# A change to a kernel

A Trainium2 kernel in raw Bass. Each change is traced through the code before it is run; then its result is given, and at the end why.

## The inputs

From the reference program:

~~~python
D_MODEL = 1024
BATCH = 1
SEQ = 512
DEPTH = 2
DEC_BATCH = 1
DEC_SEQ = 32
PAST_LEN = 256
CHUNK = 64
D_MIX = D_MODEL
D_POOL = D_MIX // 4
POOL_WINDOWS = (2, 4, 8, 16)
POOL_GROUP = D_POOL // len(POOL_WINDOWS)
POOL_HIST = max(POOL_WINDOWS) - 1
D_CONF = (D_MIX - D_POOL) // 2
CONF_WIDTH = 31
D_SC = D_MIX - D_POOL - D_CONF
SC_WIDTH = 3
D_IN = D_POOL + 2 * D_CONF + 3 * D_SC
PEER_HEADS = 8
PEER_NKEYS = 128
PEER_EXPERTS = PEER_NKEYS * PEER_NKEYS
PEER_TOPK = 16
PEER_DKEY = 128
PEER_DHALF = PEER_DKEY // 2
PEER_BLOCK = 128
EPS = 1e-6
kernel_name = 'hybrid_pool_conformer_shortconv_peer_step'
_drawn_inputs = setup_inputs
def setup_inputs(seed: int = 0) -> dict:
    key = jax.random.key(seed)
    ks = jax.random.split(key, 24)
    def nrm(k, shape, scale):
        return jax.random.normal(k, shape, jnp.float32) * scale
    return {
        'x_prompt': nrm(ks[0], (BATCH, SEQ, D_MODEL), 1.0),
        'x_sample': nrm(ks[1], (DEC_BATCH, DEC_SEQ, D_MODEL), 1.0),
        'state_pool': nrm(ks[2], (DEPTH, DEC_BATCH, POOL_HIST, D_POOL), 1.0),
        'state_dwconv': nrm(ks[3], (DEPTH, DEC_BATCH, CONF_WIDTH - 1, D_CONF), 0.5),
        'state_shortconv': nrm(ks[4], (DEPTH, DEC_BATCH, SC_WIDTH - 1, D_SC), 1.0),
        'g_mix': 1.0 + nrm(ks[5], (DEPTH, D_MODEL), 0.02),
        'w_in': nrm(ks[6], (DEPTH, D_MODEL, D_IN), D_MODEL ** -0.5),
        'w_pool': nrm(ks[7], (DEPTH, len(POOL_WINDOWS), POOL_GROUP, POOL_GROUP), POOL_GROUP ** -0.5),
        'pool_scale': 1.0 + nrm(ks[8], (DEPTH, D_POOL), 0.02),
        'w_dw': nrm(ks[9], (DEPTH, CONF_WIDTH, D_CONF), CONF_WIDTH ** -0.5),
        'b_dw': nrm(ks[10], (DEPTH, D_CONF), 0.02),
        'ln_g': 1.0 + nrm(ks[11], (DEPTH, D_CONF), 0.02),
        'ln_b': nrm(ks[12], (DEPTH, D_CONF), 0.02),
        'w_sc': nrm(ks[13], (DEPTH, SC_WIDTH, D_SC), SC_WIDTH ** -0.5),
        'w_out': nrm(ks[14], (DEPTH, D_MIX, D_MODEL), D_MIX ** -0.5),
        'g_ffn': 1.0 + nrm(ks[15], (DEPTH, D_MODEL), 0.02),
        'w_q': nrm(ks[16], (DEPTH, D_MODEL, PEER_HEADS * PEER_DKEY), D_MODEL ** -0.5),
        'sub_keys': nrm(ks[17], (DEPTH, PEER_HEADS, 2, PEER_NKEYS, PEER_DHALF), PEER_DHALF ** -0.5),
        'expert_u': nrm(ks[18], (DEPTH, PEER_EXPERTS, D_MODEL), D_MODEL ** -0.5),
        'expert_v': nrm(ks[19], (DEPTH, PEER_EXPERTS, D_MODEL), PEER_HEADS ** -0.5),
        'g_final': 1.0 + nrm(ks[20], (D_MODEL,), 0.02),
    }
def setup_inputs(seed=0):
    import zlib
    import numpy as np
    out = dict(_drawn_inputs(seed))
    spreads = {}
    factors = {'ln_b': 2.804, 'g_final': 2.953}
    for name, (base, spread) in spreads.items():
        noise = np.random.default_rng([zlib.crc32(name.encode()), seed]).standard_normal(out[name].shape)
        drawn = base * np.exp(spread * noise) if base else spread * noise
        out[name] = __import__('jax').numpy.asarray(drawn.astype(out[name].dtype))
    for name, factor in factors.items():
        out[name] = (out[name] * factor).astype(out[name].dtype)
    return out
~~~

## The kernel

This version passes the check below. Parts that the changes do not touch are left out, as marked.

~~~python
import math
from contextlib import ExitStack
import concourse.bass as bass
from concourse import mybir
ALU = mybir.AluOpType
ACT = mybir.ActivationFunctionType
AX = mybir.AxisListType
F32 = mybir.dt.float32
U32 = mybir.dt.uint32
I32 = mybir.dt.int32
# ... lines 11 to 37 stand in the diff
    DP, DC, DSC = A["state_pool"].shape[3], A["state_dwconv"].shape[3], A["state_shortconv"].shape[3]
    HP, HC, HS = A["state_pool"].shape[2], A["state_dwconv"].shape[2], A["state_shortconv"].shape[2]
    NE = A["expert_u"].shape[1]
    HEADS, NK, DH = A["sub_keys"].shape[1], A["sub_keys"].shape[3], A["sub_keys"].shape[4]
    TOPK = 16
    KPICK = HEADS * TOPK
# ... lines 44 to 48 left out
    ITEMS = len(ORDER)
    COPIES = P // LS
    SPICK = KPICK // COPIES
# ... lines 52 to 54 left out
    def layer(m):
        return ORDER[m][0]
    def is_sample(m):
        return ORDER[m][1] == TILES - 1
    def first_tile(m):
        return ORDER[m][1] == 0
    def width(m):
        return LS if is_sample(m) else P
    def loads(m):
        return COPIES if is_sample(m) else 1
    def outputs_state(m):
        return ORDER[m][1] >= TILES - 2
    def state_count(m):
        return sum(outputs_state(i) for i in range(m + 1))
    def samples(m):
        return sum(is_sample(i) for i in range(m + 1))
    def above(m):
        return ORDER.index((layer(m) - 1, ORDER[m][1]))
    def share(weight, t0, t1, lo, hi, tick):
        if not t0 <= tick < t1:
            return range(0)
        whole = sum(weight[t0:t1])
        return range(*(lo + math.floor((hi - lo) * sum(weight[t0:t]) / whole + 1e-9) for t in (tick, tick + 1)))
# ... lines 78 to 84 stand in the diff
        both = [((i + 0.5) / len(part), p, key) for p, part in enumerate((some, others)) for i, key in enumerate(part)]
        return [key for _, _, key in sorted(both)]
    FETCHES = [key for n in range(ITEMS + 1) for tick in range(TICKS) for key in merged(u_at(n, tick), v_at(n, tick))]
    AT = {key: i for i, key in enumerate(FETCHES)}
    assert len(AT) == sum(picks(v) + width(v) for v in range(ITEMS))
    def landed(engine, key):
        engine.wait_ge(s_row[AT[key] % RING], 16 * (AT[key] // RING + 1))
    def done(engine, key):
        engine.wait_ge(s_free[AT[key] % RING], AT[key] // RING + 1)
    def last_u(n):
        return "u", n, picks(n) - 1
    def last_v(v):
        return "v", v, width(v) - 1
    def place(v, i):
        return (0, i) if is_sample(v) else (i % 4, i // 4)
    GROUPS = [(v, g) for v in range(ITEMS) for g in range(width(v) // GROUP)]
    def groups_at(n, tick):
# ... lines 102 to 111 stand in the diff
        return [(i, v) for i, (what, v, _, at) in enumerate(X_PLAN) if at == (n, tick) and what != "norm"]
    def norms_at(n, tick):
        return [(i, v) for i, (what, v, _, at) in enumerate(X_PLAN) if at == (n, tick) and what != "sum"]
    SUMS = [v for what, v, _, _ in X_PLAN if what != "norm"]
    NORMS = [v for what, v, _, _ in X_PLAN if what != "sum"]
    assert SUMS == list(range(ITEMS))
    def stored(v):
        return 16 * (X_PLAN.index(next(x for x in X_PLAN if x[0] == "sum" and x[1] == v)) + 1)
    eu = A["expert_u"].rearrange("l e d -> (l e) d")
    ev = A["expert_v"].rearrange("l e d -> (l e) d")
    with ExitStack() as ctx:
        def sb(name, shape, dt=F32):
            return ctx.enter_context(nc.sbuf_tensor(name, shape, dt))
# ... lines 125 to 129 left out
        w_out = sb("w_out_sb", [P, DC8, D])
        w_q = sb("w_q_sb", [P, DC8, D])
        keys = sb("keys", [P, HEADS, NK])
        rows = sb("rows", [P, RING, D])
        xb = sb("x_mix", [P, D])
        x_out = sb("x_out", [P, D])
        hT = sb("hT", [P, DC8, P])
        yT = sb("yT", [P, DC8, P])
        qT = yT
        work = sb("work", [P, 2048])
        zbuf = sb("zbuf", [P, CC, HC + P])
# ... lines 141 to 151 stand in the diff
        ident = sb("ident", [P, P])
        ones = sb("ones", [P, P])
        iota_i = sb("iota_i", [P, TOPK], I32)
        iota_f = sb("iota_f", [P, TOPK])
        w_pool = sb("w_pool_sb", [P, DEPTH, CP, P])
        chan = sb("chan", [P, DEPTH, CC, HC + 1 + 3 + HS + 1])
        gain = sb("gain", [P, DEPTH, 2 * DC8 + CP])
        stat = sb("stat", [P, 16])
        hsum = sb("hsum", [P, HEADS])
        rcnt = sb("rcnt", [P, CP, TOPK])
        eps = sb("eps", [P, 1])
# ... lines 163 to 175 left out
        cand = work[:, 0:512].rearrange("p (h a b) -> p h a b", h=2, a=TOPK)
        left = work[:, 512:1024]
        onehot = [work[:, o:o + 512].rearrange("p (h s m) -> p h s m", h=2, s=TOPK) for o in (0, 512)]
        tv = work[:, 1408:1472].rearrange("p (h q k) -> p h q k", h=2, q=2)
        ti = work[:, 1472:1536].bitcast(U32).rearrange("p (h q k) -> p h q k", h=2, q=2)
        tif = work[:, 1536:1600].rearrange("p (h q k) -> p h q k", h=2, q=2)
        bj = work[:, 1600:1632].bitcast(U32).rearrange("p (h k) -> p h k", h=2)
        ab = work[:, 1632:1696].bitcast(U32).rearrange("p (q h k) -> p q h k", q=2, h=2)
        abf = work[:, 1696:1760].rearrange("p (q h k) -> p q h k", q=2, h=2)
# ... lines 185 to 191 stand in the diff
        p_sh, p_sb = tri(psA[:, 0:384]), tri(psA[:, 384:768])
        p_sc01, p_sc2 = tri(psA[:, 768:1024]), tri(psB[:, 0:128])
        p_mean, p_var = psB[:, 128:256], psB[:, 256:384]
        p_ya = tri(psB[:, 512:768])
        TAPS = HC // CONV_TICKS + 1
        def taps_of(tick):
            return range(TAPS * (tick - CONV), min(TAPS * (tick - CONV + 1), HC + 1))
        STATE_CHUNKS = [(ubuf, c, HP) for c in range(CP)] + [(zbuf, c, HC) for c in range(CC)] + \
                       [(mbuf, c, HS) for c in range(CS)]
# ... lines 201 to 235 left out
        s_mean = sem("ln_sum")
# ... lines 237 to 244 left out
        s_yp = sem("yT_pool_set")
        s_yb = sem("yT_conf_set")
        s_yc = sem("yT_short_set")
# ... lines 248 to 268 left out
        s_free = [sem(f"row_done_{j}") for j in range(RING)]
        s_gelu = sem("gelu_done")
        s_coef = sem("coefficients_made")
        s_cturn = sem("coefficients_turned")
        s_cT = sem("turned_coefficients_kept")
# ... lines 274 to 279 left out
        dve_step = sem("dve_step")
# ... lines 281 to 296 left out
        def _(sp):
# ... lines 298 to 336 left out
            def load_states(m):
                l = layer(m)
# ... lines 339 to 342 left out
            def store_states(m):
                l, o = layer(m), "sample" if is_sample(m) else "prompt"
                sp.wait_ge(s_nsc, state_count(m))
                sp.dma_start(O["new_pool_" + o][l, 0], upper[0:HP, 0:DP]).then_inc(s_nso, 16)
                sp.dma_start(O["new_dwconv_" + o][l, 0], upper[0:HC, DP:DP + DC]).then_inc(s_nso, 16)
                sp.dma_start(O["new_shortconv_" + o][l, 0], upper[0:HS, DP + DC:D]).then_inc(s_nso, 16)
# ... lines 349 to 360 stand in the diff
                    load_x(m + 1)
            def edges(n, tick):
                for i, v in loads_at(n, tick):
# ... lines 364 to 368 left out
                    sp.dma_start(x_out[0:width(v), :], x_mid[rows_of(v), :]).then_inc(s_xo, 16)
                for i, v in sums_at(n, tick):
                    if X_PLAN[i][0] == "sum":
                        sp.wait_ge(s_yend, v + 1)
                        sp.dma_start(x_mid[rows_of(v), :], x_out[0:width(v), :]).then_inc(s_xost, 16)
                for i, v in norms_at(n, tick):
                    sp.wait_ge(s_fin, NORMS.index(v) + 1)
                    k = ORDER[v][1]
                    dst = O["y_sample"][0] if is_sample(v) else O["y_prompt"][0, k * P:(k + 1) * P, :]
                    sp.dma_start(dst, x_out[0:width(v), :]).then_inc(s_xost, 16)
# ... lines 379 to 392 left out
                if (n, tick) == (ITEMS - 1, 1):
                    sp.wait_ge(s_xst, 16 * ITEMS)
                    sp.wait_ge(s_xn2, ITEMS)
# ... lines 396 to 411 left out
            sp.wait_ge(s_xost, 16 * len(X_PLAN))
            sp.wait_ge(s_nso, 48 * state_count(ITEMS - 1))
            sp.wait_ge(s_xst, 16 * ITEMS)
        @block.gpsimd
        def _(pool):
            nc.gpsimd.memset(w_pool[:, :, :, :], 0.0).then_inc(s_wpz, 1)
            nc.gpsimd.memset(ident[:, :], 0.0).then_inc(s_const, 1)
            nc.gpsimd.iota(iota_i[:, :], pattern=[[1, TOPK]], base=0, channel_multiplier=0).then_inc(s_const, 1)
            pool.wait_ge(s_const, 2)
            nc.gpsimd.affine_select(out=ident[:, :], in_=ident[:, :], compare_op=ALU.not_equal, fill=1.0,
                                    base=0, pattern=[[-1, P]], channel_multiplier=1).then_inc(s_const, 1)
            for at, (kind, m, i) in enumerate(FETCHES):
                j = at % RING
                if kind == "u":
                    if is_sample(m) and i == 0:
                        pool.wait_ge(s_ids, 4 * m + 4)
                    elif i % SPICK == 0:
                        pool.wait_ge(s_ids, 4 * m + i // SPICK + 1)
                    table, index = eu, ids[:, m % 2, i:i + 1]
                else:
# ... lines 432 to 438 stand in the diff
                                             in_offset=bass.IndirectOffsetOnAxis(ap=index, axis=0))\
                    .then_inc(s_row[j], 16)
        @block.scalar
        def _(act):
            steps = [0]
            def step(ins):
                ins.then_inc(act_step, 1)
                steps[0] += 1
            def settle():
                act.wait_ge(act_step, steps[0])
            def rms_std(src, junk, out, n, done):
                step(nc.scalar.activation(junk, src, ACT.Square, accum_out=stat[0:n, out:out + 1]))
                settle()
                nc.scalar.activation(stat[0:n, out + 1:out + 2], stat[0:n, out:out + 1], ACT.Sqrt,
                                     bias=eps[0:n, :], scale=1.0 / D).then_inc(done, 1)
            def norm_rows(m, col, inverted, done):
                act.wait_ge(inverted, m + 1)
                nc.scalar.activation(xn, xb[:, :], ACT.Copy, scale=stat[:, col + 1:col + 2]).then_inc(done, 1)
            def keep_keys():
                act.wait_ge(s_ktT, 1)
                nc.scalar.copy(keys[:, :, :].rearrange("p h n -> p (h n)"), acc[:, :]).then_inc(s_kset, 1)
                nc.scalar.copy(x_out[:, :], psH[:, :]).then_inc(s_k1, 1)
            def mixer(m, tick):
                l = layer(m)
                L = width(m)
                if tick == NORM:
                    act.wait_ge(s_x, x_loads(m))
                    if m == 0:
# ... lines 467 to 475 stand in the diff
                    nc.scalar.activation(sig[:, :, 0:L], p_gate[:, :, 0:L], ACT.Sigmoid).then_inc(s_sig, 1)
# ... lines 477 to 506 stand in the diff
                    for q in range(2):
                        nc.scalar.copy(qT[:, 4 * q:4 * q + 4, :], tri(psB[:, 512 * q:512 * q + 512]))\
                            .then_inc(s_qT, 1)
                if tick == FINISH:
                    act.wait_ge(s_e, m + 1)
                    nc.scalar.activation(best[:, :], best[:, :], ACT.Exp).then_inc(s_exp, 1)
# ... lines 513 to 529 stand in the diff
                    dst = dst.rearrange("p (b a) -> p b a", a=4)
                    src = src.rearrange("p (a b) -> p b a", a=4)[:, g * GROUP // 4:(g + 1) * GROUP // 4, :]
                nc.scalar.copy(dst, src).then_inc(s_strip, 1)
            def final_std(i, v):
                n = width(v)
                if X_PLAN[i][0] == "both":
# ... lines 536 to 539 left out
            act.wait_ge(s_ones, 1)
            for tick in range(TICKS):
# ... lines 542 to 549 stand in the diff
                    if n + 1 < ITEMS:
                        mixer(n + 1, tick)
# ... lines 552 to 554 left out
        def _(pe):
            def turn(out, in_, n=P):
                return nc.tensor.transpose(out, in_, ident[0:n, 0:n])
            def params():
# ... lines 559 to 564 left out
                for l in range(DEPTH):
                    n = 2 * DC8 + CP
                    last = turn(psH[:, l * 64:l * 64 + n], rows[0:n, 1, l * P:(l + 1) * P], n)
                last.then_inc(s_prmT, 1)
            def turn_keys():
                pe.wait_ge(s_kld, 16 * DEPTH)
                pe.wait_ge(s_prmS, 2)
                for l, dst in enumerate((acc, psH)):
                    for h in range(HEADS):
                        last = turn(dst[:, h * P:(h + 1) * P], rows[:, 2 + l, h * P:(h + 1) * P])
                last.then_inc(s_ktT, 1)
            def project_out(m, c, start, stop):
                pe.wait_ge(s_wout, 16 * (layer(m) + 1))
                for half in (0, 512):
                    last = nc.tensor.matmul(psA[:, half:half + 512], yT[:, c, :], w_out[:, c, half:half + 512],
                                            start=start, stop=stop)
                if stop:
                    last.then_inc(s_mix, 1)
            def project(m, dst, first, k):
                pe.wait_ge(s_win[k // 2], 16 * (layer(m) + 1))
                for c in range(DC8):
                    o = first + c * P
                    last = nc.tensor.matmul(dst[:, c * P:c * P + width(m)], w_in[:, k, o:o + P], hT[:, k, 0:width(m)],
                                            start=k == 0 and c % 4 == 0, stop=k == DC8 - 1, skip_group_check=True)
                return last
            def mixer(m, tick):
                l = layer(m)
                L = width(m)
                if tick == NORM:
                    if is_sample(m):
                        pe.wait_ge(s_hst, 48 * samples(m))
# ... lines 596 to 602 stand in the diff
                    last.then_inc(s_t1, 1)
                if tick == PROJ_A:
                    pe.wait_ge(s_hT, m + 1)
                    if is_sample(m):
                        pe.wait_ge(s_hist, samples(m))
                for first, dst, o, made in ((PROJ_A, psB, 0, s_pA), (PROJ_B, psA, D, s_pB)):
                    if tick in (first, first + 1):
                        for k in range(4 * (tick - first), 4 * (tick - first) + 4):
                            last = project(m, dst, o, k)
                            if k < DC8 - 1:
                                yield
                        if tick == first + 1:
                            last.then_inc(made, 1)
                if tick == PROJ_C:
                    pe.wait_ge(s_z, m + 1)
                    for k in range(DC8):
# ... lines 619 to 663 stand in the diff
                    project_out(m, 2, False, False)
                    yield
# ... lines 666 to 672 stand in the diff
                    for c in range(DC8):
                        last = turn(psB[:, c * P:(c + 1) * P], xn[:, c * P:(c + 1) * P])
                    last.then_inc(s_t2, 1)
                if tick in (QUERY, QUERY + 1):
                    if tick == QUERY:
                        pe.wait_ge(s_hT2, m + 1)
                        pe.wait_ge(s_wq, 16 * (l + 1))
                    for k in range(4 * (tick - QUERY), 4 * (tick - QUERY) + 4):
                        for h in range(HEADS):
                            last = nc.tensor.matmul(psB[:, h * P:(h + 1) * P], w_q[:, k, h * P:(h + 1) * P], hT[:, k, :],
# ... lines 683 to 686 left out
                    if tick == QUERY + 1:
                        last.then_inc(s_qry, 1)
                if tick == SCORES:
# ... lines 690 to 693 left out
                    for q, dst, made in ((0, psA, s_sc), (1, psB, s_sc2)):
                        yield
                        pe.wait_ge(s_qT, 2 * m + 1 + q)
                        for h in range(4 * q, 4 * q + 4):
                            for half in range(2):
                                r = slice(half * DH, (half + 1) * DH)
                                o = 512 * half + NK * (h % 4)
                                last = nc.tensor.matmul(dst[:, o:o + NK], qT[r, h, :], keys[r, h, :],
                                                        start=True, stop=True)
                        last.then_inc(made, 1)
                if tick == FINISH:
                    pe.wait_ge(s_idf, m + 1)
# ... lines 706 to 712 stand in the diff
                last.then_inc(s_h, 1)
            def turn_coefficients(n):
                pe.wait_ge(s_coef, n + 1)
# ... lines 716 to 724 stand in the diff
                    for _, v, i in some:
                        at = AT["v", v, i]
                        k = GROUPS.index((v, i // GROUP))
                        if half == 0:
                            if i == 0 and v:
                                pe.wait_ge(s_yend, v)
                            if i % GROUP == 0:
                                pe.wait_ge(s_strip, k + 1)
                            landed(pe, ("v", v, i))
                        a, b = place(v, i)
                        first = (k % 2 * GROUP + i % GROUP + 1) * LS - 1 - b
                        last = nc.tensor.matmul(acc[LS * a:LS * (a + 1), half:half + 512], strip[:, first:first + LS],
                                                rows[:, at % RING, half:half + 512], start=b == 0, stop=b == LS - 1,
                                                skip_group_check=True)
                        if half:
                            last.then_inc(s_free[at % RING], 1)
            params()
            pe.wait_ge(s_ones, 1)
# ... lines 743 to 760 stand in the diff
        def _(dve):
            steps = [0]
            def step(ins):
                ins.then_inc(dve_step, 1)
                steps[0] += 1
# ... lines 766 to 768 left out
            def chain(ins):
                step(ins)
                settle()
# ... lines 772 to 851 left out
            def short_conv(m):
# ... lines 853 to 870 left out
                if is_sample(m):
                    dve.wait_ge(s_yp, m + 1)
# ... lines 873 to 875 left out
                dve.sem_inc(s_yc, 1)
# ... lines 877 to 896 left out
            def top_keys(m, pair):
                q = pair // 2
                src = psB if q else psA
# ... lines 900 to 918 left out
            def experts(m, pair):
# ... lines 920 to 934 left out
                for half in range(2):
                    settle(1)
                    step(nc.vector.tensor_reduce(ij[:, half, :, :], onehot[half], AX.X, ALU.add))
                settle()
                o = 2 * pair * TOPK
                chain(nc.vector.scalar_tensor_tensor(
                    out=idf[:, o:o + 2 * TOPK], in0=ij[:, 0, :, :].rearrange("p h k -> p (h k)"),
                    scalar=float(NK), in1=ij[:, 1, :, :].rearrange("p h k -> p (h k)"),
                    op0=ALU.mult, op1=ALU.add))
                if pair == HEADS // 2 - 1:
                    dve.sem_inc(s_idf, 1)
                r, first = (slice(pair * LS, (pair + 1) * LS), 0) if is_sample(m) else (slice(0, P), o)
# ... lines 947 to 966 stand in the diff
                chain(nc.vector.tensor_tensor(b3, b3, hsum[:, :].unsqueeze(2).to_broadcast([P, HEADS, TOPK]),
                                              ALU.mult))
# ... lines 969 to 982 stand in the diff
                        step(nc.vector.tensor_copy(ubuf[:, :, 0:HP], ph[:, 0:CP, 0:HP]))
                        step(nc.vector.tensor_copy(zbuf[:, :, 0:HC], ph[:, CP:CP + CC, 0:HC]))
                        step(nc.vector.tensor_copy(mbuf[:, :, 0:HS], ph[:, CP + CC:DC8, 0:HS]))
                        settle()
                        dve.sem_inc(s_hist, 1)
# ... lines 988 to 1001 stand in the diff
                if CONV <= tick < CONV + CONV_TICKS:
                    yield from taps(m, taps_of(tick))
                    if tick == CONV + CONV_TICKS - 1:
# ... lines 1005 to 1026 stand in the diff
                    dve.sem_inc(s_yr, 1)
                if tick == STATES and outputs_state(m):
                    dve.wait_ge(s_nst, state_count(m))
                    for n, cols in ((HP, slice(0, DP)), (HC, slice(DP, DP + DC)), (HS, slice(DP + DC, D))):
# ... lines 1031 to 1057 stand in the diff
                if r == 0:
# ... lines 1059 to 1065 stand in the diff
                dve.wait_ge(s_xo, 16 * (i + 1))
                nc.vector.tensor_tensor(x_out[0:n, :], acc[0:n, :], x_out[0:n, :], ALU.add).then_inc(s_yend, 1)
            def final_norm(v):
                n, col = width(v), final_column(v)
                dve.wait_ge(s_gfin, 16)
                dve.wait_ge(s_fstd, NORMS.index(v) + 1)
                chain(invert_std(col, n))
                nc.vector.scalar_tensor_tensor(out=x_out[0:n, :], in0=x_out[0:n, :], scalar=stat[0:n, col + 1:col + 2],
                                               in1=xb[0:n, :], op0=ALU.mult, op1=ALU.mult).then_inc(s_fin, 1)
            consts()
            for tick in range(TICKS):
                for _ in mixer(0, tick):
                    pass
            for n in range(ITEMS + 2):
# ... lines 1080 to 1086 stand in the diff
                    picked = u_at(n, tick)
                    if n + 1 < ITEMS:
                        for _ in mixer(n + 1, tick):
                            if picked:
                                take_row(n, picked.pop(0)[2])
# ... lines 1092 to 1098 left out
def kernel(**inputs):
# ... lines 1100 to 1105 left out
    for name in _INS:
        a = _np.ascontiguousarray(inputs[name])
        arrays[f"in_{name}"] = a
        ins[name] = nc.dram_tensor(f"in_{name}", a.shape, _mybir.dt.from_np(a.dtype), kind="ExternalInput").ap()
# ... lines 1110 to 1120 left out
~~~

## The check

Each version is built for the chip and then run in the instruction-level simulator with its race detector on. The run must end, and the outputs must be finite and agree with the reference within bounds. A version can fail by a data race, a semaphore race, a deadlock, NaN or inf, wrong values, a read of memory that it has not written, or a refusal by the build. The simulator fills memory that was never written with NaN and refuses most reads of bytes that still belong to an earlier tile. The race detector takes semaphore waits and drains, with what follows from them, as order. Queue order serves between TensorE's matmuls and transposes, except in the row-tile case below; on another engine it does not order a compute instruction's write after an earlier compute instruction's read, whatever the distance. It also counts as data races, when nothing orders them, two engines on one PSUM bank and 32-partition quadrant, reads included; two matmuls from different row tiles of one tiling mode into one bank and quadrant; and two Pool instructions in which different Q7 cores both read or both write the same 16 partitions, the cores being counted from each operand's start partition. A wait on an engine's compute instruction covers its earlier compute instructions. Most reads of SBUF or PSUM bytes last written under another tensor's name are refused, padding included.

## Change 1, to the kernel above

~~~diff
--- before.py
+++ after.py
@@ -11,27 +11,31 @@
 P = 128
 RING = 10
 GROUP = 8
-TICKS = 32
+TICKS = 42
 EPS = 1e-6
 LOWEST = -3.0e38
-NORM, PROJ_A, GATE_SIGMOID, PROJ_B, CONV, PROJ_C, POOLING, SH_COPY, SHORT, CENTRE, SCALE, W_OUT, STATES = \
-    1, 2, 4, 4, 6, 7, 8, 9, 10, 10, 11, 12, 14
-NORM2, FFN_H, QUERY, SCORES, ROUTE, FINISH, LOAD_X = 15, 16, 16, 18, 18, 30, 29
+NORM, NORM_ROWS, TURN_X, HT_SET, PROJ_A, PROJ_B, GATE_SIGMOID, HISTORY, GLU = 0, 1, 2, 3, 4, 6, 6, 6, 7
+CONV, PROJ_C, POOLING, SH_COPY, POOL_MIX, POOL_KEEP, SHORT, MEAN, CENTRE = 8, 8, 9, 9, 10, 11, 12, 12, 13
+OUT_A, OUT_B, SQUARE, VAR, SCALE, SILU, REPEAT, OUT_C, STATES, X1 = 13, 14, 14, 15, 16, 17, 18, 18, 19, 19
+STD2, NORM2, TURN_X1, HT2_SET, QUERY, SCORES, ROUTE, FINISH, LOAD_X = 20, 21, 22, 23, 24, 26, 27, 39, 24
+TURN_H = 40
 CONV_TICKS = 4
 ORDER = [(0, 0), (0, 1), (0, 2), (0, 3), (0, 4), (1, 0), (1, 1), (1, 4), (1, 2), (1, 3)]
-U_WEIGHT = [0, 3, 7, 7, 7, 7, 1, 1, 1, 1, 2, 4, 4, 5, 5, 5, 7, 7, 3] + [1.5] * 11 + [5, 6]
-V_WEIGHT = [4, 3, 0, 0, 0, 0, 6, 6, 8, 5, 4, 4, 4, 4, 4, 4, 0, 0, 3] + [5] * 11 + [3, 3]
-U_END = {0: 16, 1: 22, 2: 26}
-V_PLAN = {0: [(17, 32, 0, 0, 88)], 1: [(0, 20, 0, 88, 128), (23, 32, 1, 0, 56)],
-          2: [(0, 25, 1, 56, 128), (27, 32, 2, 0, 24)], 3: [(0, 32, 2, 24, 128)], 4: [(1, 32, 3, 0, 88)],
-          5: [(0, 11, 3, 88, 128), (14, 28, 4, 0, 32)], 6: [(1, 32, 5, 0, 128)], 7: [(1, 32, 6, 0, 88)],
-          8: [(0, 11, 6, 88, 128), (14, 28, 7, 0, 32)], 9: [(1, 32, 8, 0, 128)], 10: [(1, 32, 9, 0, 128)]}
-X_PLAN = [("sum", 0, (1, 10), (1, 21)), ("sum", 1, (2, 14), (2, 26)), ("sum", 2, (3, 20), (4, 0)),
-          ("sum", 3, (5, 4), (5, 11)), ("sum", 4, (5, 20), (5, 28)), ("sum", 5, (6, 20), (7, 0)),
-          ("sum", 6, (8, 4), (8, 11)), ("sum", 7, (8, 20), (8, 28)), ("norm", 5, (9, 3), (9, 5)),
-          ("norm", 6, (9, 8), (9, 10)), ("norm", 7, (9, 13), (9, 15)), ("both", 8, (9, 20), (10, 0)),
+U_WEIGHT = [0, 5, 5, 6, 7, 7, 7, 7, 1, 1, 1, 1, 2] + [6] * 11 + [7, 7, 0, 0] + [0] * 14
+V_WEIGHT = [4, 3, 3, 2, 0, 0, 0, 0, 5, 7, 6, 6, 5] + [3] * 11 + [0, 0, 3, 5] + [5] * 11 + [3, 3, 3]
+U_END = [26] * 10
+GELU, WEIGH, TURN = 0, 1, 2
+V_PLAN = {0: [(29, 42, 0, 0, 56)], 1: [(0, 27, 0, 56, 128), (29, 42, 1, 0, 56)],
+          2: [(0, 27, 1, 56, 128), (29, 42, 2, 0, 56)], 3: [(0, 27, 2, 56, 128), (29, 42, 3, 0, 56)],
+          4: [(0, 27, 3, 56, 128), (29, 42, 4, 0, 32)], 5: [(29, 42, 5, 0, 56)],
+          6: [(0, 27, 5, 56, 128), (29, 42, 6, 0, 56)], 7: [(0, 27, 6, 56, 128), (29, 42, 7, 0, 32)],
+          8: [(29, 42, 8, 0, 56)], 9: [(0, 27, 8, 56, 128), (29, 42, 9, 0, 56)], 10: [(0, 42, 9, 56, 128)]}
+X_PLAN = [("sum", 0, (1, 10), (1, 28)), ("sum", 1, (2, 10), (2, 28)), ("sum", 2, (3, 10), (3, 28)),
+          ("sum", 3, (4, 10), (4, 28)), ("sum", 4, (4, 36), (5, 0)), ("sum", 5, (6, 10), (6, 28)),
+          ("sum", 6, (7, 10), (7, 28)), ("sum", 7, (7, 36), (8, 0)), ("norm", 5, (9, 2), (9, 4)),
+          ("norm", 6, (9, 8), (9, 10)), ("norm", 7, (9, 14), (9, 16)), ("both", 8, (9, 20), (9, 28)),
           ("both", 9, (10, 20), (11, 0))]
-SWITCH, SWITCH_W_IN, SWITCH_W_OUT, SWITCH_W_Q = 3, 8, 13, 20
+SWITCH, SWITCH_W_IN, SWITCH_W_OUT, SWITCH_W_Q = 3, 9, 19, 27
 def build(nc, A, O):
     DEPTH, D = A["g_mix"].shape
     SEQ, LS = A["x_prompt"].shape[1], A["x_sample"].shape[1]
@@ -78,7 +82,7 @@
     def picks(n):
         return SPICK if is_sample(n) else KPICK
     def u_at(n, tick):
-        return [("u", n, r) for r in share(U_WEIGHT, 0, U_END.get(n, TICKS), 0, picks(n), tick)] if 0 <= n < ITEMS else []
+        return [("u", n, r) for r in share(U_WEIGHT, 0, U_END[n], 0, picks(n), tick)] if 0 <= n < ITEMS else []
     def v_at(n, tick):
         return [("v", v, i) for t0, t1, v, lo, hi in V_PLAN.get(n, ()) for i in share(V_WEIGHT, t0, t1, lo, hi, tick)]
     def merged(some, others):
@@ -102,10 +106,8 @@
         after = v_at(n, tick + 1) if tick + 1 < TICKS else v_at(n + 1, 0)
         return [(v, i // GROUP) for _, v, i in after if i % GROUP == 0]
     assert [g for n in range(ITEMS + 1) for tick in range(TICKS) for g in groups_at(n, tick)] == GROUPS
-    def ended(n, tick):
-        if tick == 0 and 0 < n <= ITEMS and U_END.get(n - 1, TICKS) == TICKS:
-            return [n - 1]
-        return [n] if n < ITEMS and tick and U_END.get(n) == tick else []
+    def ended(n, tick, ago):
+        return [n] if n < ITEMS and tick == U_END[n] + ago else []
     def loads_at(n, tick):
         return [(i, v) for i, (_, v, at, _) in enumerate(X_PLAN) if at == (n, tick)]
     def sums_at(n, tick):
@@ -141,11 +143,11 @@
         ubuf = sb("ubuf", [P, CP, HP + P])
         mbuf = sb("mbuf", [P, CS, HS + P])
         strip = sb("strip", [P, (HALVES + 1) * LS])
-        coefT = sb("coefT", [P, 2, P])
+        coefT = sb("coefT", [P, P])
         ids = sb("ids", [P, 2, KPICK], U32)
-        idsT = sb("idsT", [P, 3, P], U32)
-        gates = sb("gates", [P, 2, KPICK])
-        dots = sb("dots", [P, 2, KPICK])
+        idsT = sb("idsT", [P, 2, P], U32)
+        gates = sb("gates", [P, KPICK])
+        dots = sb("dots", [P, KPICK])
         coef = sb("coef", [P, KPICK])
         idf = sb("idf", [P, KPICK])
         best = sb("best", [P, KPICK])
@@ -185,7 +187,6 @@
         ij = work[:, 1760:1824].rearrange("p (q h k) -> p q h k", q=2, h=2)
         laid = strip[:, LS - 1:LS - 1 + HALVES * LS].rearrange("p (s o) -> p s o", o=LS)[:, :, 0]
         psA, psB, psH, acc = ps("psA"), ps("psB"), ps("psH"), ps("acc")
-        SPARE = 1024 - P
         def tri(ap):
             return ap.rearrange("p (c t) -> p c t", t=P)
         p_u, p_val, p_gate = tri(psB[:, 0:256]), tri(psB[:, 256:640]), tri(psB[:, 640:1024])
@@ -349,12 +350,12 @@
             def mixer(m, tick):
                 if tick == 0 and is_sample(m):
                     load_states(m)
-                if m == 0 and tick == CENTRE:
+                if m == 0 and tick == SQUARE:
                     sp.wait_ge(s_k1, 1)
                     sp.dma_start(keys_1, x_out[:, :]).then_inc(s_k1st, 16)
-                if tick == STATES + 1 and outputs_state(m):
+                if tick == STD2 and outputs_state(m):
                     store_states(m)
-                if tick == NORM2:
+                if tick == X1:
                     sp.wait_ge(s_x1, m + 1)
                     sp.dma_start(x_mid[rows_of(m), :], xb[0:width(m), :]).then_inc(s_xst, 16)
                 if tick == LOAD_X and m + 1 < ITEMS:
@@ -432,7 +433,7 @@
                     if i == 0:
                         pool.wait_ge(s_idsT, m + 1)
                     a, b = place(m, i)
-                    table, index = ev, idsT[:, m % 3, LS * a + b:LS * a + b + 1]
+                    table, index = ev, idsT[:, m % 2, LS * a + b:LS * a + b + 1]
                 if at >= RING:
                     pool.wait_ge(s_free[j], at // RING)
                 nc.gpsimd.indirect_dma_start(out=rows[:, j, :], out_offset=None, in_=table[:, :],
@@ -467,9 +468,8 @@
                         act.wait_ge(s_prmS, 2)
                     else:
                         act.wait_ge(s_idsT, m)
-                    if m >= 2:
-                        act.wait_ge(s_cT, m - 1)
                     rms_std(xb[:, :], psA[:, :], 0, P, s_std1)
+                if tick == NORM_ROWS:
                     norm_rows(m, 0, s_inv1, s_xn)
                 if tick == GATE_SIGMOID:
                     act.wait_ge(s_pA, m + 1)
@@ -477,30 +477,33 @@
                 if tick == SH_COPY:
                     act.wait_ge(s_pB, m + 1)
                     nc.scalar.copy(shc[:, :, 0:L], p_sh[:, :, 0:L]).then_inc(s_sh, 1)
+                if tick == POOL_KEEP:
                     act.wait_ge(s_ya, m + 1)
                     for c in range(CP):
                         step(nc.scalar.activation(yT[:, c, 0:L], p_ya[:, c, 0:L], ACT.Copy,
                                                   scale=gain[:, l, 2 * DC8 + c:2 * DC8 + c + 1]))
                     settle()
                     act.sem_inc(s_yp, 1)
-                if tick == CENTRE:
+                if tick == SQUARE:
                     if m == 0:
                         keep_keys()
                     act.wait_ge(s_d, m + 1)
                     nc.scalar.activation(sig[:, :, 0:L], zc[:, :, 0:L], ACT.Square).then_inc(s_sq, 1)
-                if tick == SCALE:
+                if tick == VAR:
                     act.wait_ge(s_var, m + 1)
                     nc.scalar.activation(lnstd[:, 0:L], p_var[:, 0:L], ACT.Sqrt, bias=eps[:, :],
                                          scale=1.0 / DC).then_inc(s_lstd, 1)
+                if tick == SILU:
                     act.wait_ge(s_xhat, m + 1)
                     for c in range(CC):
                         step(nc.scalar.activation(yT[:, CP + c, 0:L], zc[:, c, 0:L], ACT.Silu,
                                                   bias=chan[:, l, c, LNB:LNB + 1], scale=chan[:, l, c, LNG:LNG + 1]))
                     settle()
                     act.sem_inc(s_yb, 1)
-                if tick == NORM2:
+                if tick == STD2:
                     act.wait_ge(s_x1, m + 1)
                     rms_std(xb[:, :], psA[:, :], 2, P, s_std2)
+                if tick == NORM2:
                     norm_rows(m, 2, s_inv2, s_xn2)
                 if tick == SCORES:
                     act.wait_ge(s_qry, m + 1)
@@ -513,17 +516,17 @@
             def gelu_of(n):
                 done(act, last_u(n))
                 cols = picks(n)
-                nc.scalar.activation(dots[:, n % 2, 0:cols], dots[:, n % 2, 0:cols], ACT.Gelu).then_inc(s_gelu, 1)
+                nc.scalar.activation(dots[:, 0:cols], dots[:, 0:cols], ACT.Gelu).then_inc(s_gelu, 1)
             def keep_coefficients(n):
                 act.wait_ge(s_cturn, n + 1)
-                nc.scalar.copy(coefT[:, n % 2, 0:width(n)], psA[:, SPARE:SPARE + width(n)]).then_inc(s_cT, 1)
+                nc.scalar.copy(coefT[:, 0:width(n)], psH[:, 0:width(n)]).then_inc(s_cT, 1)
             def lay_out(v, g):
                 k = GROUPS.index((v, g))
                 act.wait_ge(s_cT, v + 1)
                 if k >= 2:
                     u, before = GROUPS[k - 2]
                     done(act, ("v", u, GROUP * (before + 1) - 1))
-                dst, src = laid[:, k % 2 * GROUP:(k % 2 + 1) * GROUP], coefT[:, v % 2, :]
+                dst, src = laid[:, k % 2 * GROUP:(k % 2 + 1) * GROUP], coefT[:, :]
                 if is_sample(v):
                     src = src[:, g * GROUP:(g + 1) * GROUP]
                 else:
@@ -542,8 +545,9 @@
                 mixer(0, tick)
             for n in range(ITEMS + 2):
                 for tick in range(TICKS):
-                    for v in ended(n, tick):
+                    for v in ended(n, tick, GELU):
                         gelu_of(v)
+                    for v in ended(n, tick, TURN):
                         keep_coefficients(v)
                     for i, v in norms_at(n, tick):
                         final_std(i, v)
@@ -596,7 +600,7 @@
                         for i, (_, _, n) in enumerate(STATE_CHUNKS):
                             last = turn(psB[:, i * 32:i * 32 + n], upper[0:n, i * P:(i + 1) * P], n)
                         last.then_inc(s_hstT, 1)
-                    yield
+                if tick == TURN_X:
                     pe.wait_ge(s_xn, m + 1)
                     for c in range(DC8):
                         last = turn(psA[:, c * P:(c + 1) * P], xn[:, c * P:(c + 1) * P])
@@ -619,45 +623,46 @@
                         last = nc.tensor.matmul(p_sc2[:, 0, 0:L], w_in[:, k, 2 * D:D_IN], hT[:, k, 0:L],
                                                 start=k == 0, stop=k == DC8 - 1)
                     last.then_inc(s_pC, 1)
-                if tick == SH_COPY:
+                if tick == POOL_MIX:
                     pe.wait_ge(s_wp, 16 * DEPTH * len(WINDOWS))
                     pe.wait_ge(s_pd, m + 1)
                     for c in range(CP):
                         last = nc.tensor.matmul(p_ya[:, c, 0:L], w_pool[:, l, c, :], pdif[:, c, 0:L],
                                                 start=True, stop=True)
                     last.then_inc(s_ya, 1)
-                if tick == CENTRE:
+                if tick == MEAN:
                     if m == 0:
                         turn_keys()
                     pe.wait_ge(s_zc, m + 1)
-                    pe.wait_ge(s_yc, m + 1)
                     for c in range(CC):
                         last = nc.tensor.matmul(p_mean[:, 0:L], ones[:, :], zc[:, c, 0:L],
                                                 start=c == 0, stop=c == CC - 1)
                     last.then_inc(s_mean, 1)
-                    yield
+                if tick == OUT_A:
                     pe.wait_ge(s_yp, m + 1)
+                    pe.wait_ge(s_yc, m + 1)
                     project_out(m, 0, True, False)
                     yield
                     project_out(m, 1, False, False)
+                if tick == OUT_B:
+                    project_out(m, 5, False, False)
                     yield
-                    project_out(m, 5, False, False)
+                    project_out(m, 6, False, False)
+                if tick == VAR:
                     pe.wait_ge(s_sq, m + 1)
                     for c in range(CC):
                         last = nc.tensor.matmul(p_var[:, 0:L], ones[:, :], sig[:, c, 0:L],
                                                 start=c == 0, stop=c == CC - 1)
                     last.then_inc(s_var, 1)
-                if tick == SCALE:
-                    project_out(m, 6, False, False)
                     yield
                     project_out(m, 7, False, False)
-                if tick == W_OUT:
+                if tick == OUT_C:
                     if outputs_state(m):
                         pe.wait_ge(s_lstd, m + 1)
                         for i, (buf, c, n) in enumerate(STATE_CHUNKS):
                             last = turn(psB[0:n, i * P:(i + 1) * P], buf[:, c, L:L + n])
                         last.then_inc(s_nst, 1)
-                    yield
+                        yield
                     pe.wait_ge(s_yb, m + 1)
                     if is_sample(m):
                         pe.wait_ge(s_yr, samples(m))
@@ -666,7 +671,7 @@
                     project_out(m, 3, False, False)
                     yield
                     project_out(m, 4, False, True)
-                if tick == NORM2:
+                if tick == TURN_X1:
                     pe.wait_ge(s_xn2, m + 1)
                     if outputs_state(m):
                         pe.wait_ge(s_nsc, state_count(m))
@@ -706,7 +711,7 @@
                     turn(psA[:, 0:L], idf[0:L, :], L).then_inc(s_iT, 1)
             def turn_h(n):
                 if n:
-                    done(pe, last_u(n - 1))
+                    pe.wait_ge(s_cT, n)
                 pe.wait_ge(s_hT2, n + 1)
                 for c in range(DC8):
                     last = turn(psH[:, c * P:(c + 1) * P], hT[:, c, :])
@@ -716,9 +721,9 @@
                 if is_sample(n):
                     for q in range(COPIES):
                         r = slice(q * LS, (q + 1) * LS)
-                        last = nc.tensor.matmul(psA[r, SPARE:SPARE + LS], coef[r, 0:SPICK], ident[r, r], start=True, stop=True)
+                        last = nc.tensor.matmul(psH[r, 0:LS], coef[r, 0:SPICK], ident[r, r], start=True, stop=True)
                 else:
-                    last = turn(psA[:, SPARE:SPARE + P], coef[:, :])
+                    last = turn(psH[:, 0:P], coef[:, :])
                 last.then_inc(s_cturn, 1)
             def add_tokens(some):
                 for half in (0, 512):
@@ -743,18 +748,20 @@
             for tick in range(TICKS):
                 for _ in mixer(0, tick):
                     pass
+            turn_h(0)
             for n in range(ITEMS + 1):
                 for tick in range(TICKS):
-                    if tick == 0 and n < ITEMS:
-                        turn_h(n)
-                    for v in ended(n, tick):
+                    for v in ended(n, tick, TURN):
                         turn_coefficients(v)
+                    if tick == TURN_H and n + 1 < ITEMS:
+                        turn_h(n + 1)
                     tokens = v_at(n, tick)
+                    some = 2 if len(tokens) > len(u_at(n, tick)) else 1
                     if n + 1 < ITEMS:
                         for _ in mixer(n + 1, tick):
                             if tokens:
-                                add_tokens([tokens.pop(0)])
-                    some = 2 if n == ITEMS or V_WEIGHT[tick] > U_WEIGHT[tick] + 2 else 1
+                                add_tokens(tokens[:some])
+                                tokens = tokens[some:]
                     for i in range(0, len(tokens), some):
                         add_tokens(tokens[i:i + some])
         @block.vector
@@ -947,20 +954,21 @@
                 chain(nc.vector.tensor_scalar(ids[r, m % 2, first:first + SPICK], idf[r, o:o + SPICK],
                                               float(layer(m) * NE), None, ALU.add))
                 dve.sem_inc(s_ids, 1)
-            def finish_routing(m):
+            def logits(m):
                 b3 = best[:, :].rearrange("p (h k) -> p h k", k=TOPK)
                 chain(nc.vector.tensor_copy(hsum[:, :], b3[:, :, 0]))
                 chain(nc.vector.tensor_tensor(b3, b3, hsum[:, :].unsqueeze(2).to_broadcast([P, HEADS, TOPK]),
                                               ALU.subtract))
                 dve.sem_inc(s_e, 1)
-                yield
-                if m >= 3:
-                    done(dve, last_v(m - 3))
+            def turned_ids(m):
+                if m >= 2:
+                    done(dve, last_v(m - 2))
                 dve.wait_ge(s_iT, m + 1)
-                chain(nc.vector.tensor_scalar(idsT[:, m % 3, 0:width(m)], psA[:, 0:width(m)], float(layer(m) * NE),
+                chain(nc.vector.tensor_scalar(idsT[:, m % 2, 0:width(m)], psA[:, 0:width(m)], float(layer(m) * NE),
                                               None, ALU.add))
                 dve.sem_inc(s_idsT, 1)
-                yield
+            def softmax(m):
+                b3 = best[:, :].rearrange("p (h k) -> p h k", k=TOPK)
                 dve.wait_ge(s_exp, m + 1)
                 chain(nc.vector.tensor_reduce(hsum[:, :], b3, AX.X, ALU.add))
                 chain(nc.vector.reciprocal(hsum[:, :], hsum[:, :]))
@@ -969,14 +977,14 @@
                 spans = [(slice(q * LS, (q + 1) * LS), slice(q * SPICK, (q + 1) * SPICK)) for q in range(COPIES)] \
                     if is_sample(m) else [(slice(0, P), slice(0, KPICK))]
                 for r, cols in spans:
-                    step(nc.vector.tensor_copy(gates[r, m % 2, 0:cols.stop - cols.start], best[r, cols]))
+                    step(nc.vector.tensor_copy(gates[r, 0:cols.stop - cols.start], best[r, cols]))
                 settle()
             def mixer(m, tick):
                 l, L = layer(m), width(m)
-                if tick == NORM:
+                if tick == NORM_ROWS:
                     dve.wait_ge(s_std1, m + 1)
                     invert_std(0).then_inc(s_inv1, 1)
-                    yield
+                if tick == HT_SET:
                     if is_sample(m):
                         dve.wait_ge(s_hstT, samples(m))
                         ph = psB[:, 0:256].rearrange("p (i t) -> p i t", t=32)
@@ -988,14 +996,14 @@
                         yield
                     dve.wait_ge(s_t1, m + 1)
                     scale_turned(psA, l, 0).then_inc(s_hT, 1)
-                if tick == CONV:
+                if tick == HISTORY:
                     yield from histories(m)
                     dve.wait_ge(s_pA, m + 1)
                     step(nc.vector.tensor_copy(ubuf[:, :, HP:HP + L], p_u[:, :, 0:L]))
+                if tick == GLU:
                     dve.wait_ge(s_sig, m + 1)
                     chain(nc.vector.tensor_tensor(zbuf[:, :, HC:HC + L], p_val[:, :, 0:L], sig[:, :, 0:L], ALU.mult))
                     dve.sem_inc(s_z, 1)
-                    yield
                 if tick == POOLING:
                     yield from pool_windows(m)
                     yield
@@ -1005,22 +1013,19 @@
                         settle()
                         dve.sem_inc(s_zc, 1)
                 if tick == SHORT:
-                    yield
                     yield from short_conv(m)
                 if tick == CENTRE:
-                    yield
                     dve.wait_ge(s_mean, m + 1)
                     nc.vector.scalar_tensor_tensor(
                         out=zc[:, :, 0:L], in0=p_mean[:, 0:L].unsqueeze(1).to_broadcast([P, CC, L]),
                         scalar=-1.0 / DC, in1=zc[:, :, 0:L], op0=ALU.mult, op1=ALU.add).then_inc(s_d, 1)
                 if tick == SCALE:
-                    yield
                     dve.wait_ge(s_lstd, m + 1)
                     chain(nc.vector.reciprocal(lnstd[:, 0:L], lnstd[:, 0:L]))
                     nc.vector.tensor_tensor(zc[:, :, 0:L], zc[:, :, 0:L],
                                             lnstd[:, 0:L].unsqueeze(1).to_broadcast([P, CC, L]), ALU.mult)\
                         .then_inc(s_xhat, 1)
-                if tick == W_OUT and is_sample(m):
+                if tick == REPEAT and is_sample(m):
                     dve.wait_ge(s_yb, m + 1)
                     repeat(CP, CP + CC)
                     settle()
@@ -1031,27 +1036,30 @@
                         step(nc.vector.tensor_copy(upper[0:n, cols], psB[0:n, cols]))
                     settle()
                     dve.sem_inc(s_nsc, 1)
-                if tick == NORM2:
+                if tick == X1:
                     dve.wait_ge(s_mix, m + 1)
                     nc.vector.tensor_tensor(xb[:, :], psA[:, :], xb[:, :], ALU.add).then_inc(s_x1, 1)
-                    yield
+                if tick == NORM2:
                     dve.wait_ge(s_std2, m + 1)
                     invert_std(2).then_inc(s_inv2, 1)
-                if tick == FFN_H:
-                    yield
+                if tick == HT2_SET:
                     dve.wait_ge(s_t2, m + 1)
                     scale_turned(psB, l, DC8).then_inc(s_hT2, 1)
                 if ROUTE <= tick < FINISH:
                     pair, stage = divmod(tick - ROUTE, 3)
                     yield from (top_keys, top_sums, experts)[stage](m, pair)
                 if tick == FINISH:
-                    yield from finish_routing(m)
+                    logits(m)
+                if tick == FINISH + 1:
+                    turned_ids(m)
+                if tick == FINISH + 2:
+                    softmax(m)
             def weigh(n):
                 cols = picks(n)
                 dve.wait_ge(s_gelu, n + 1)
                 if n:
                     dve.wait_ge(s_cturn, n)
-                nc.vector.tensor_tensor(coef[:, 0:cols], dots[:, n % 2, 0:cols], gates[:, n % 2, 0:cols], ALU.mult)\
+                nc.vector.tensor_tensor(coef[:, 0:cols], dots[:, 0:cols], gates[:, 0:cols], ALU.mult)\
                     .then_inc(s_coef, 1)
             def take_row(n, r):
                 j = AT["u", n, r] % RING
@@ -1059,7 +1067,7 @@
                     dve.wait_ge(s_h, n + 1)
                 landed(dve, ("u", n, r))
                 nc.vector.tensor_tensor_reduce(rows[:, j, :], rows[:, j, :], psH[:, :], 1.0, 0.0,
-                                               ALU.mult, ALU.add, dots[:, n % 2, r:r + 1]).then_inc(s_free[j], 1)
+                                               ALU.mult, ALU.add, dots[:, r:r + 1]).then_inc(s_free[j], 1)
             def take_sums(i, v):
                 n = width(v)
                 done(dve, last_v(v))
@@ -1080,7 +1088,7 @@
                 for tick in range(TICKS):
                     for i, v in sums_at(n, tick):
                         take_sums(i, v)
-                    for v in ended(n, tick):
+                    for v in ended(n, tick, WEIGH):
                         weigh(v)
                     for i, v in norms_at(n, tick):
                         final_norm(v)
~~~

### Trace

1. The hunks, in order.
 - Constants: `TICKS` 32 to 42, new stage ticks, new `U_WEIGHT`, `V_WEIGHT`, `U_END`, `V_PLAN`, `X_PLAN`, `SWITCH_*`.
 - `u_at` and `ended`: all picks end at tick 26; GELU, WEIGH and TURN follow at 26, 27 and 28.
 - Buffers: `coefT`, `gates` and `dots` become single; `idsT` has two slots.
 - `SPARE` removed: turned coefficients move from psA to psH[:, 0:128].
 - Sync engine: state stores, `x_mid` stores and the `keys_1` store get new ticks. Pool: `idsT` index `m % 2`.
 - Scalar: stages split; the `s_cT` wait at NORM goes.
 - Tensor: stages split; `s_yc` wait moves from before the mean to OUT_A; `turn_h(n)` waits `s_cT`, runs at tick 40; `add_tokens` takes one or two.
 - Vector: stages split; `finish_routing` becomes `logits`, `turned_ids`, `softmax`.

2. Plans. `U_WEIGHT` has 13+11+4+14 = 42 entries. `V_WEIGHT` has 13+11+4+11+3 = 42. Tokens run 0: 0–56 in n=0, 56–128 in n=1, and so on; item 4 (a sample) gets 0–32 in n=4, item 7 gets 0–32 in n=7, item 9 ends in n=10. That is the order of `GROUPS`, and a group starting at (10, 0) is laid out at (9, 41). The assertions hold.

3. Can the row ring deadlock? The u weights sum to 130 for 128 picks, so at most about 7 per tick. V over ticks 0..26 sums to 77 for 72 tokens. The busiest ticks, 13..23, carry about 6 + 3 fetches. No tick holds 11, so a fetch reuses only a slot used in an earlier tick. A tick has fewer than 8 tokens, so `lay_out` of group k waits for a group k-2 that ended by the current tick. Closed.

4. psH is shared by turned rows and coefficients. `take_row` reads psH for item n until tick 25. `gelu_of` does `done(act, last_u(n))`, `weigh` waits `s_gelu`, and `turn_coefficients` does `pe.wait_ge(s_coef, n + 1)`, so psH is free of Vector reads. The Scalar copy increments `s_cT`, and `turn_h(n + 1)` does `pe.wait_ge(s_cT, n)` with its own argument, hence n+1 increments. For `turn_h(0)`, the copy of psH to `x_out` precedes `s_xn2`, then `s_t2`, then `s_hT2`. Closed.

5. Single `dots`: `take_row(n+1, 0)` overwrites what `weigh(n)` read on the same engine, so queue order is not enough. It waits `s_h`, whose chain is `turn_h` ← `s_cT` ← `s_cturn` ← `s_coef`, incremented by `weigh(n)`. Closed. Single `gates`: `softmax(n+1)` at tick 41 follows `turned_ids`, whose wait on `s_iT` comes from a TensorE instruction issued after its `s_coef` wait at tick 28. Closed.

6. Single `coefT`: `keep_coefficients(v)` at (v, 28) overwrites what `lay_out(v-1, last)` read. It waits `s_cturn`, and TensorE had already waited `s_strip` for the last group of v-1 by tick 26. Closed. For `idsT`, m=2 at (1, 40) waits `last_v(0)`, consumed by (1, 26); m=9 at (8, 40) waits `last_v(7)`, consumed in n=7. No overwrite and no cycle.

7. `X_PLAN`: sum 0 at (1, 28) precedes item 1's tokens at (1, 29), which wait `s_yend`. Sum 4 at (5, 0) precedes item 7's x load, made from mixer(6) at (5, 24). Sum 8 at (9, 28) precedes item 9's tokens. Closed.

8. psB early in an item: `s_z` (Vector, tick 7) follows its reads of `p_u` and `p_val` and its wait on `s_sig`. PROJ_C at tick 8 waits `s_z` before writing `p_sc2`. POOL_MIX writes psB 512:768, the other bank, after the gate read. Closed.

9. The moved wait. The layout line is `p_sc01, p_sc2 = tri(psA[:, 768:1024]), tri(psB[:, 0:128])`, followed by `p_mean, p_var = psB[:, 128:256], psB[:, 256:384]`. In fp32, columns 0:512 are one 2 KiB bank, so `p_sc2` and `p_mean` share psB's first bank on all 128 partitions. Formerly the mean came after `pe.wait_ge(s_zc, m + 1)` and `pe.wait_ge(s_yc, m + 1)`. Now only `s_zc` is before it, and `s_yc` is waited at OUT_A, tick 13. Does anything read `p_sc2` between `s_zc` and `s_yc`?

10. `s_zc` is incremented at `tick == CONV + CONV_TICKS - 1`, which is 11. `short_conv(m)` runs at SHORT = 12, so the Vector engine issues it after the increment. The printed Scalar stages copy `p_sh`, never `p_sc2`. GpSimd and DMA cannot reach PSUM, and TensorE cannot read it. The reader of `p_sc2` is therefore a Vector instruction. The body of `short_conv` is mostly left out, but it ends in `dve.sem_inc(s_yc, 1)`, and `p_sc2` is the third chunk of the short-convolution gate, which multiplies the convolved product. The convolution input needs `shc`, copied at tick 9, so that multiply belongs in this function.

11. Does another edge order them? First trip, m=0, tick 12: `turn_keys` waits `s_kld` and `s_prmS`, both unrelated to `short_conv`. Then `s_zc >= 1` passes after tick 11's taps. TensorE starts three matmuls into psB[:, 128:256] while the Vector engine begins `short_conv`. Middle trip, m=4: the last earlier TensorE waits are `s_pd` at tick 10 and `s_zc`, both incremented before `short_conv`. m=9 is the same. The write of `p_mean` and the read of `p_sc2` have no order. The columns differ, but the Trainium skill's PSUM page says a TensorE write and a VectorE read on one bank and quadrant collide even at disjoint columns, and the check counts this as a race.

12. Later stages. `p_var` is written after `s_sq`, which follows `s_d`, the read of `p_mean`. `project_out` into psA waits `s_yc`, so `p_sc01` is safe. OUT_C's state turns wait `s_lstd`, after the read of `p_var`. At NORM the Scalar junk write to psA waits `s_idsT`, after the Vector read of psA. The switches at ticks 9, 19 and 27 fall after PROJ_C, OUT_C and QUERY. These close.

13. Ranking: the single-buffer changes are covered by semaphore chains and the plans have no cycle. The one fault is the mean matmul at tick 12 of the first item, unordered with the Vector read of `p_sc2` in the same psB bank. The remaining doubt is that the reading line itself is left out. The forecast is a PSUM bank race reported in mixer(0).

Verdict before the run: it fails with a data race (chance of passing: 10 in 100).

### Result

The version failed with a data race.

~~~text
PsumBankConflict: PSUM bank conflict (core 0): DVE READ(psB) and the earlier PE WRITE(psB) both use PSUM bank 2, partitions 0-31, and nothing orders them: the earlier instruction is PE instruction #173 and engine DVE is only synchronized with PE instructions through #152.
Prior Instruction I-10043 :  PE Matmult out=[dt.float32@psB_set+128:[[1024, 128], [1, 128]]] in=[dt.float32@work_set+256:[[2048, 128], [1, 128]], dt.float32@ones_set:[[128, 128], [1, 128]]] start_tensor_calc=False stop_tensor_calc=True tile_size=(128, 128) tile_position=(0, 0)  update:S[ln_sum]++1
Current Instruction I-16699 : DVE TensorTensor out=[dt.float32@mbuf_set+262:[[390, 128], [1, 128]]] in=[dt.float32@psB_set:[[1024, 128], [1, 128]], dt.float32@work_set+1856:[[2048, 128], [1, 128]]] op=AluOpType.mult  update:S[dve_step]++1
~~~

## Trying a fix

Steps 9 to 11 found this fault: PE instruction #173, I-10043, is the last `p_mean` matmul at `psB_set+128`, and I-16699 is the DVE read of `p_sc2`, both in PSUM bank 2. DVE is synchronized only through #152. The mean needs the `s_yc` wait back before it; OUT_A follows in TensorE's queue.

~~~diff
--- before.py
+++ after.py
@@ -635,4 +635,5 @@
                         turn_keys()
                     pe.wait_ge(s_zc, m + 1)
+                    pe.wait_ge(s_yc, m + 1)
                     for c in range(CC):
                         last = nc.tensor.matmul(p_mean[:, 0:L], ones[:, :], zc[:, c, 0:L],
@@ -641,5 +642,4 @@
                 if tick == OUT_A:
                     pe.wait_ge(s_yp, m + 1)
-                    pe.wait_ge(s_yc, m + 1)
                     project_out(m, 0, True, False)
                     yield
~~~

`short_conv` raises `s_yc` at its end, so the mean now follows the `p_sc2` read, and `project_out` stays behind the same wait. The new risk is a cycle at tick 12: Vector there needs rows whose ring slots were freed in earlier ticks, and for a sample `s_yp` from tick 11, neither of which needs TensorE's tick 12. A second fault in left-out lines, such as an overlap in `work`, is the remaining doubt. Chance of passing: 84 in 100.

The patched version passed the check.

That `s_yc` is raised after the read of `p_sc2` rests on the left-out body of `short_conv`; the passing run bears it out. The patched version was not run on a chip. The patch cures the fault. It gives up the overlap of the mean matmuls with `short_conv`, while the rest of the change stays. A semaphore raised right after the multiply that reads `p_sc2` would order the mean behind less of `short_conv`; that line is left out, and this form was not run.

## Why change 1 failed

The deciding rule is in the Trainium skill's PSUM page: a TensorE write and a VectorE read in one bank and quadrant collide even at disjoint columns. In the first kernel, `pe.wait_ge(s_yc, m + 1)` stood before the mean and protected the same layout. A chip would be exposed to error 1004 and wrong read data whenever the two overlap (not run).

The trace in hindsight. Steps 9 to 11 decided it. Step 10 is false where it says `p_sc2` "multiplies the convolved product". The message's multiply writes `mbuf_set+262`, and with a row of 390 = 3 × 130 that is 2 × 130 + 2: chunk 2 just past the two history columns, so it makes the convolution's input. Step 10 also rested on the left-out body of `short_conv`; the message settles that a DVE multiply reads `p_sc2` without order against the mean matmul. Step 11 is loose where it calls `s_pd` and `s_zc` the last earlier TensorE waits for m=4: `add_tokens` at ticks 10 and 11 of n=3 also waits, through `landed` and on `s_strip`. Those rows are fetched after slots freed in earlier ticks, and the strips are laid out a tick before their tokens, all before `short_conv`, so its conclusion stands.

To carry over. When a wait is moved below a matmul in a raw kernel, list every read and write by another engine in the matmul's PSUM bank and 32-partition quadrants, disjoint columns included. Check that each one is still ordered against the matmul by other waits or drains, or by what follows from them.
